# A change to a kernel

A Trainium2 kernel in Tile for eight cores. Each change is traced through the code before it is run; then its result is given, and at the end why.

## The inputs

From the reference program:

~~~python
D_MODEL = 2048
BATCH = 1
SEQ = 256
DEPTH = 1
GLA_HEADS = 4
GLA_DK = D_MODEL // 2 // GLA_HEADS
GLA_DV = D_MODEL // GLA_HEADS
GLA_QK_W = GLA_HEADS * GLA_DK
GLA_V_W = GLA_HEADS * GLA_DV
GLA_LOWRANK = 16
GLA_GATE_NORM = 16.0
GLA_CHUNK = 64
DIL_PATTERNS = ((128, 1), (512, 4), (2048, 16))
DIL_SLOTS = 8
DIL_HEAD_DIM = 128
DIL_W = DIL_SLOTS * DIL_HEAD_DIM
DIL_STEPS = 128
DIL_BLOCK = 128
N_DIL_HEADS = len(DIL_PATTERNS) * DIL_SLOTS
REL_BUCKETS = 32
REL_MAX_DIST = 2048
D_FF = -(-8 * D_MODEL // (3 * 256)) * 256
RMS_EPS = 1e-6
NEG_INF = -1e30
D_IN = 2 * GLA_QK_W + 2 * GLA_V_W + GLA_LOWRANK + 3 * len(DIL_PATTERNS) * DIL_W + 2 * D_MODEL
kernel_name = "hybrid_gla_dilated_gated_merge"
_first_inputs = setup_float32
_narrow_inputs = setup_float32
~~~

The reference program's inputs, by name, type and shape, before any split over the cores:

~~~text
x: bfloat16 [1, 256, 2048]
attn_norm: bfloat16 [1, 2048]
w_in: bfloat16 [1, 2048, 19472]
w_gk_up: bfloat16 [1, 16, 1024]
b_gk: bfloat16 [1, 1024]
gla_norm: bfloat16 [1, 512]
b_gate: bfloat16 [1, 4096]
w_branch_gla: bfloat16 [1, 2048, 2048]
w_branch_dil: bfloat16 [1, 1024, 2048]
w_out: bfloat16 [1, 2048, 2048]
ffn_norm: bfloat16 [1, 2048]
w_ffn_in: bfloat16 [1, 2048, 11264]
w_ffn_out: bfloat16 [1, 5632, 2048]
rel_bias: bfloat16 [32, 24]
final_norm: bfloat16 [2048]
~~~

## The kernel

This version passes the check below.

~~~python
import math
import ml_dtypes
import numpy as np
import concourse.bass as bass
from concourse import mybir
BF = mybir.dt.bfloat16
F32 = mybir.dt.float32
U8 = mybir.dt.uint8
ACTF = mybir.ActivationFunctionType
ALU = mybir.AluOpType
AX = mybir.AxisListType
PE = mybir.EngineType.PE
ENG = {PE, mybir.EngineType.DVE, mybir.EngineType.Activation, mybir.EngineType.Pool}
ALL = ("core_a", "core_b", "hbm")
HEAD = ("core_a", "core_b")
D = 2048
NK = D // 128
FF = 5632
FC = FF // 8
EPS = 1e-6
NEG = -1e30
OFF_K, OFF_V, OFF_G, OFF_LR, OFF_DIL = 1024, 2048, 4096, 6144, 6160
OFF_GA = OFF_DIL + 9 * 1024
OFF_GB = OFF_GA + 2048
DILS = (1, 4, 16)
def input_shard_spec():
    return {
        "w_gk_up": (None, None, HEAD),
        "b_gk": (None, HEAD),
        "gla_norm": (None, "hbm"),
        "w_branch_gla": (None, None, ALL),
        "w_branch_dil": (None, None, ALL),
        "w_out": (None, None, ALL),
        "ffn_norm": (None, ALL),
        "w_ffn_out": (None, None, ALL),
        "final_norm": (ALL,),
    }
def _bucket(dist):
    max_exact = 16
    d = np.maximum(dist, 1).astype(np.float64)
    large = max_exact + (np.log(d / max_exact) / math.log(2048 / max_exact) * 16).astype(np.int64)
    large = np.minimum(large, 31)
    return np.where(dist < max_exact, dist, large).astype(np.int32)
def _onehot():
    t = np.zeros((33, 3, 512), np.float32)
    y = np.arange(512)
    dist = 256 - y
    for g, dil in enumerate(DILS):
        ok = (dist >= 0) & (dist % dil == 0) & (dist <= 128 * dil)
        b = _bucket(np.clip(dist, 0, None))
        for i in range(512):
            t[b[i] if ok[i] else 32, g, i] = 1.0
    return t.reshape(33, 1536).astype(ml_dtypes.bfloat16)
def kernel(tc, ins, outs):
    nc = tc.nc
    out = outs[0]
    V, S, G, T, SY = nc.vector, nc.scalar, nc.gpsimd, nc.tensor, nc.sync
    pid = nc.partition_id()
    hd = pid // 2
    w_in = ins["w_in"][0].rearrange("(k p) c -> p k c", p=128)
    w_fi = ins["w_ffn_in"][0].rearrange("(k p) (t c) -> p k t c", p=128, t=2)
    x_in = ins["x"][0].rearrange("(t p) c -> p t c", p=128)
    c_onehot = nc.inline_tensor(_onehot(), name="c_onehot")
    ident_np = np.eye(128, dtype=np.float32)
    c_idb = nc.inline_tensor(ident_np.astype(ml_dtypes.bfloat16), name="c_idb")
    c_flip = nc.inline_tensor(np.ascontiguousarray(ident_np[::-1]).astype(ml_dtypes.bfloat16), name="c_flip")
    jj, ii = np.meshgrid(np.arange(128), np.arange(128), indexing="ij")
    am = ((jj <= ii) & (jj // 64 == ii // 64)).astype(np.uint8)
    c_am = nc.inline_tensor(np.concatenate([am, am], 1), name="c_am")
    bt_dram = nc.dram_tensor("bt_dram", [1, 1536], BF)
    from contextlib import ExitStack
    sync_dep = mybir.DependencyInfo(mybir.DependencyClass.Sync, mybir.DependencyReason.SCHED_ONLY)
    wq = []
    def wload(out_ap, in_ap, depth=4):
        ins_ = SY.dma_start(out=out_ap, in_=in_ap)
        wq.append(ins_.ins)
        while hold:
            tc.add_manual_dep(ins_.ins, hold.pop().name, sync_dep, reason="held until the exchange is out")
        if depth and len(wq) > depth:
            tc.add_manual_dep(ins_.ins, wq[-1 - depth].name, sync_dep, reason="bounded prefetch")
    hold = []
    def gate_after(i):
        hold.append(i.ins)
    fl = lambda ap: ap.rearrange("p a b -> p (a b)")
    GRP = [list(range(8))]
    HS = [slice(0, 128), slice(128, 256)]
    CH = [(0, 2), (2, 4), (4, 6)]
    es = ExitStack()
    with es:
        P = es.enter_context(tc.sbuf_pool(name="persist", bufs=1))
        WR = es.enter_context(tc.sbuf_pool(name="wreg", bufs=1))
        PS = es.enter_context(tc.psum_pool(name="ps", bufs=1))
        def psum(shape, dt=F32, tag="mm"):
            return PS.tile(shape, dt, name=tag, tag=tag, bufs={"mm": 3, "att": 3, "sc": 1}[tag])
        wQ = WR.tile([128, NK, 256], BF, name="wQ", offset=0)
        wD = WR.tile([128, NK, 1152], BF, name="wD", offset=8192)
        xr = WR.tile([128, 2, D], BF, name="xr", offset=45056)
        wV = WR.tile([128, NK, 256], BF, name="wV", offset=53248)
        wGo = WR.tile([128, NK, 256], BF, name="wGo", offset=61440)
        wF = WR.tile([128, NK, 2 * FC], BF, name="wF", offset=0)
        wX = WR.tile([128, 8, 6, 256], BF, name="wX", offset=45056)
        wG = P.tile([128, NK, 512], BF, name="wG")
        wBd = P.tile([128, 8, 256], BF, name="wBd")
        wBg = P.tile([128, NK, 256], BF, name="wBg")
        wO = P.tile([128, NK, 256], BF, name="wO")
        idb = P.tile([128, 128], BF, name="idb")
        idf = P.tile([128, 128], F32, name="idf")
        vecT = P.tile([128, 32], F32, name="vecT")
        halfb = P.tile([128, 4], F32, name="halfb")
        hgla = P.tile([128, 2], F32, name="hgla")
        hffn = P.tile([128, 2], F32, name="hffn")
        mhalf = P.tile([128, 2], F32, name="mhalf")
        ones_bf = P.tile([128, 1], BF, name="ones_bf")
        gfin = P.tile([128, 256], BF, name="gfin")
        xT = P.tile([128, 2, 256], F32, name="xT")
        xTg = P.tile([128, 2, 256], F32, name="xTg")
        tgate = P.tile([128, 4, 256], BF, name="tgate")
        t1 = P.tile([128, 2, 256], F32, name="t1")
        x1b = P.tile([128, 2, 256], BF, name="x1b")
        stats_all = P.tile([128, 8, 2], F32, name="stats_all")
        lr_all = P.tile([128, 256], BF, name="lr_all")
        qk_all = P.tile([128, 8, 2, 256], BF, name="qk_all")
        rx = P.tile([128, 9, 256], BF, name="rx")
        od_all = P.tile([128, 8, 256], BF, name="od_all")
        og_all = [P.tile([128, 8, 2, 128], BF, name=f"og_all{h}") for h in range(2)]
        cc1 = tc.collective(
            replica_groups=GRP,
            sems=7,
            shared_outs=[stats_all[:], lr_all[:], qk_all[:], rx[:, 0:8, :], od_all[:]] + [t[:] for t in og_all],
        )
        def sender(cc):
            sems = list(cc.sems)
            def send(dst, src, pat, how="repeat"):
                sm = sems.pop(0)
                cc.remote_dma_broadcast_einops(dst, src, remote_sem=sm, **{how: pat})
                cc.wait_inc(sm, 16, acquire=[dst])
            return send
        with tc.sbuf_pool(name="temps", bufs=1) as A, cc1 as cc, tc.manual_schedule(engines={PE}):
            send = sender(cc)
            hT = A.tile([128, NK, 256], BF, name="hT")
            f2k = lambda name, shape: A.tile(shape, F32, name=name, tag="f2k", bufs=5)
            def x_load(q):
                SY.dma_start(out=xr[:, :, q * 512 : q * 512 + 512], in_=x_in[:, :, q * 512 : q * 512 + 512])
            def col_load(dst, base, n, step, depth=4):
                for k0 in range(0, NK, step):
                    ks = slice(k0, k0 + step)
                    wload(dst[:, ks, :], w_in[:, ks, bass.ds(base, n)], depth)
            S.dma_start(out=idb[:], in_=c_idb[:, :])
            vecA = A.tile([16, 128], BF, name="vecA")
            S.dma_start(out=vecA[:], in_=ins["attn_norm"][0].rearrange("(r c) -> r c", c=128))
            x_load(0)
            x_load(1)
            wload(wQ[:, 0:8, :], w_in[:, 0:8, bass.ds(pid * 256, 256)])
            x_load(2)
            x_load(3)
            wload(wQ[:, 8:16, :], w_in[:, 8:16, bass.ds(pid * 256, 256)])
            wlr = A.tile([128, 2, 16], BF, name="wlr")
            SY.dma_start(out=wlr[:], in_=w_in[:, bass.ds(pid * 2, 2), OFF_LR : OFF_LR + 16])
            for c0, n, step in ((0, 256, 8), (256, 256, 8), (512, 256, 8), (768, 384, 4)):
                col_load(wD[:, :, c0 : c0 + n], pid * 1152 + OFF_DIL + c0, n, step)
            col_load(wV, pid * 256 + OFF_V, 256, 8)
            xo = A.tile([128, 2, 256], BF, name="xo")
            SY.dma_start(out=xo[:], in_=x_in[:, :, bass.ds(pid * 256, 256)])
            col_load(wGo, pid * 256 + OFF_G, 256, 8)
            for j, base in enumerate((OFF_GA, OFF_GB)):
                col_load(wG[:, :, j * 256 : j * 256 + 256], pid * 256 + base, 256, 8)
            V.memset(mhalf[:], -0.5)
            V.memset(ones_bf[:], 1.0)
            warm = A.tile([128, 128], BF, name="warm")
            V.memset(warm[:], 0.5)
            scm = f2k("scm", [128, 8, 64])
            G.memset(scm[:], 1.0)
            G.memset(scm[:, :, 0:1], 0.0)
            pw = psum([128, 128], tag="sc")
            for i in range(36):
                T.matmul(pw[:], lhsT=warm[:], rhs=warm[:], start=True, stop=True)
            pv = psum([128, 16], BF, tag="sc")
            T.transpose(pv[:], vecA[:], idb[0:16, 0:16])
            V.tensor_copy(vecT[:, 0:16], pv[:])
            def x_transpose(q4):
                pt = psum([128, 4, 256], BF, tag="mm")
                kt = q4 * 4
                for j in range(4):
                    for t in range(2):
                        T.transpose(pt[:, j, t * 128 : t * 128 + 128], xr[:, t, (kt + j) * 128 : (kt + j) * 128 + 128], idb[:])
                V.tensor_tensor(hT[:, kt : kt + 2, :], pt[:, 0:2, :], vecT[:, kt : kt + 2].unsqueeze(2).to_broadcast([128, 2, 256]), ALU.mult)
                for j in (2, 3):
                    S.activation(hT[:, kt + j, :], pt[:, j, :], ACTF.Copy, scale=vecT[:, kt + j : kt + j + 1])
            def proj(ps_ap, wt, ks=range(NK)):
                for kt in ks:
                    T.matmul(ps_ap, lhsT=wt(kt), rhs=hT[:, kt, :], start=kt == 0, stop=kt == NK - 1)
            def proj_tok(ps_ap, t, wt):
                for kt in range(NK):
                    T.matmul(ps_ap, lhsT=hT[:, kt, t * 128 : t * 128 + 128], rhs=wt(kt), start=kt == 0, stop=kt == NK - 1)
            pq = [psum([128, 256], tag="att") for _ in range(2)]
            x_transpose(0)
            x_transpose(1)
            def qk(ks):
                for d in range(2):
                    proj(pq[d][:], lambda kt: wQ[:, kt, d * 128 : d * 128 + 128], ks)
            qk(range(0, 4))
            x_transpose(2)
            qk(range(4, 8))
            x_transpose(3)
            V.tensor_copy(idf[:], idb[:])
            ss = A.tile([128, 2], F32, name="ss")
            junk = A.tile([128, 8, 256], BF, name="junk", tag="u4")
            junk2 = A.tile([128, 8, 256], BF, name="junk2", tag="z4")
            S.activation(fl(junk[:]), xr[:, 0, :], ACTF.Square, accum_out=ss[:, 0:1])
            V.scalar_tensor_tensor(fl(junk2[:]), xr[:, 1, :], 1.0, xr[:, 1, :], ALU.mult, ALU.mult, accum_out=ss[:, 1:2])
            hown = A.tile([128, 2, 256], BF, name="hown")
            V.tensor_copy(hown[:], hT[:, bass.ds(pid * 2, 2), :])
            ms = A.tile([128, 2], F32, name="ms")
            V.tensor_scalar(ms[:], ss[:], 1.0 / D, EPS, ALU.mult, ALU.add)
            rs = A.tile([128, 2], F32, name="rs")
            G.tensor_tensor(rs[:], ms[:], mhalf[:], ALU.pow)
            qk(range(8, 16))
            qk_sb = A.tile([128, 2, 256], BF, name="qk_sb")
            S.copy(qk_sb[:, 0, :], pq[0][:])
            V.tensor_copy(qk_sb[:, 1, :], pq[1][:])
            send(qk_all[:], qk_sb[:], "R p v f -> S p R v f")
            plr = psum([16, 256], tag="att")
            for j in range(2):
                T.matmul(plr[:], lhsT=wlr[:, j, :], rhs=hown[:, j, :], start=j == 0, stop=j == 1)
            lr = A.tile([16, 256], BF, name="lr")
            V.tensor_copy(lr[:], plr[:])
            send(lr_all[:], lr[:], "R p f -> S (R p) f")
            wgk = A.tile([128, 256], BF, name="wgk")
            for r in range(8):
                G.dma_start(out=wgk[r * 16 : r * 16 + 16, :], in_=ins["w_gk_up"][0])
            vecs = A.tile([10, 128], BF, name="vecs")
            G.dma_start(out=vecs[8:10, :], in_=ins["b_gk"][0].rearrange("(r c) -> r c", c=128))
            G.dma_start(out=vecs[0:2, :], in_=ins["gla_norm"][0].rearrange("(r c) -> r c", c=128))
            G.dma_start(out=vecs[2:4, :], in_=ins["ffn_norm"][0].rearrange("(r c) -> r c", c=128))
            bgv = ins["b_gate"][0].rearrange("(t r c) -> t r c", t=2, c=128)
            G.dma_start(out=vecs[4:6, :], in_=bgv[0, bass.ds(pid * 2, 2), :])
            G.dma_start(out=vecs[6:8, :], in_=bgv[1, bass.ds(pid * 2, 2), :])
            rbt = A.tile([33, 3], BF, name="rbt")
            G.memset(rbt[:], NEG)
            rbv = ins["rel_bias"].rearrange("b (g s) -> b g s", s=8)
            G.dma_start(out=rbt[0:32, :].unsqueeze(2), in_=rbv[:, :, bass.ds(pid, 1)])
            onehot = A.tile([33, 1536], BF, name="onehot")
            G.dma_start(out=onehot[:], in_=c_onehot[:, :])
            flip = A.tile([128, 128], BF, name="flip")
            G.dma_start(out=flip[:], in_=c_flip[:, :])
            amask = A.tile([128, 2, 128], U8, name="amask")
            G.dma_start(out=fl(amask[:]), in_=c_am[:, :])
            prx = psum([128, 2, 128], tag="sc")
            for t in range(2):
                T.matmul(prx[:, t, :], lhsT=rs[:, t : t + 1].to_broadcast([128, 128]), rhs=idf[:], start=True, stop=True)
            rbx = A.tile([128, 1, 256], F32, name="rbx")
            V.tensor_copy(rbx[:, 0, :], fl(prx[:]))
            rbx2 = rbx[:].to_broadcast([128, 2, 256])
            us = A.tile([128, 8, 256], BF, name="us", tag="u4")
            def unit_out(i, pd):
                dst = rx[:, 8, :] if i == 8 else us[:, bass.ds((pid + i) % 8, 1), :].rearrange("p a b -> p (a b)")
                V.tensor_tensor(dst, pd[:], rbx[:, 0, :], ALU.mult)
            def unit(i):
                pd = psum([128, 256])
                proj(pd[:], lambda kt: wD[:, kt, i * 128 : i * 128 + 128])
                unit_out(i, pd)
            pd2 = [psum([128, 256]) for _ in range(2)]
            for ks in (range(0, 8), range(8, 16)):
                for i in range(2):
                    proj(pd2[i][:], lambda kt: wD[:, kt, i * 128 : i * 128 + 128], ks)
            for i in range(2):
                unit_out(i, pd2[i])
            pv2 = psum([128, 10], BF, tag="sc")
            T.transpose(pv2[:], vecs[:], idb[0:10, 0:10])
            V.tensor_copy(vecT[:, 16:26], pv2[:])
            V.tensor_scalar(halfb[:], vecT[:, 20:24], 0.5, None, ALU.mult)
            V.tensor_scalar(hgla[:], vecT[:, 16:18], 0.5, None, ALU.mult)
            V.tensor_scalar(hffn[:], vecT[:, 18:20], 0.5, None, ALU.mult)
            unit(2)
            pg = psum([128, 2, 256], tag="att")
            for d in range(2):
                T.matmul(pg[:, d, :], lhsT=wgk[:, d * 128 : d * 128 + 128], rhs=lr_all[:], start=True, stop=True)
            gl = f2k("gl", [128, 2, 256])
            V.tensor_tensor(gl[:], pg[:], rbx2, ALU.mult)
            t_abs = f2k("t_abs", [128, 512])
            for d in range(2):
                S.activation(t_abs[:, d * 256 : d * 256 + 256], gl[:, d, :], ACTF.Abs, bias=vecT[:, 24 + d : 25 + d])
            S.activation(t_abs[:], t_abs[:], ACTF.Exp, scale=-1.0)
            S.activation(t_abs[:], t_abs[:], ACTF.Ln, bias=1.0)
            for d in range(2):
                V.tensor_scalar(gl[:, d, :], gl[:, d, :], vecT[:, 24 + d : 25 + d], 0.0, ALU.add, ALU.min)
            V.tensor_tensor(t_abs[:], fl(gl[:]), t_abs[:], ALU.subtract)
            unit(3)
            bcum = f2k("bcum", [128, 512])
            V.tensor_tensor_scan(bcum[:], fl(scm[:]), t_abs[:], 0.0, ALU.mult, ALU.add)
            eb = f2k("eb", [128, 2, 256])
            S.activation(fl(eb[:]), bcum[:], ACTF.Exp, scale=1.0 / 16)
            enb = f2k("enb", [128, 2, 256])
            S.activation(fl(enb[:]), bcum[:], ACTF.Exp, scale=-1.0 / 16)
            unit(4)
            brow = A.tile([1, 3, 512], BF, name="brow")
            for g in range(3):
                pr = psum([1, 512], tag="att")
                T.matmul(pr[:], lhsT=rbt[:, g : g + 1], rhs=onehot[:, g * 512 : g * 512 + 512], start=True, stop=True)
                S.copy(brow[:, g, :], pr[:])
            G.dma_start(out=bt_dram[:, :], in_=fl(brow[:]))
            BT = A.tile([128, 3, 256], BF, name="BT")
            G.dma_start(out=BT[:], in_=bass.AP(bt_dram, 1, [[1, 128], [512, 3], [1, 256]]))
            ebr = f2k("ebr", [128, 2, 256])
            V.scalar_tensor_tensor(ebr[:], eb[:], 1.0 / 16, rbx2, ALU.mult, ALU.mult)
            G.tensor_tensor(enb[:], enb[:], rbx2, ALU.mult)
            qe = A.tile([128, 2, 256], BF, name="qe")
            V.tensor_tensor(qe[:], qk_all[:, bass.ds(hd, 1), :, :].rearrange("p a b c -> p (a b) c"), ebr[:], ALU.mult)
            unit(5)
            ke = A.tile([128, 2, 256], BF, name="ke")
            V.tensor_tensor(ke[:], qk_all[:, bass.ds(hd + 4, 1), :, :].rearrange("p a b c -> p (a b) c"), enb[:], ALU.mult)
            kte = A.tile([128, 8, 64], BF, name="kte")
            ebc = eb[:].rearrange("p d (c i) -> p (d c) i", i=64)
            V.tensor_tensor(kte[:], ke[:].rearrange("p d (c i) -> p (d c) i", i=64), ebc[:, :, 63:64].to_broadcast([128, 8, 64]), ALU.mult)
            unit(6)
            unit(7)
            send(rx[:, 0:8, :], us[:], "R p S f -> S p R f", "rearrange")
            unit(8)
            for hk in range(2):
                ks = slice(hk * 8, hk * 8 + 8)
                wload(wBg[:, ks], ins["w_branch_gla"][0].rearrange("(k p) c -> p k c", p=128)[:, ks])
            wload(wBd[:], ins["w_branch_dil"][0].rearrange("(k p) c -> p k c", p=128))
            for hk in range(2):
                ks = slice(hk * 8, hk * 8 + 8)
                wload(wO[:, ks], ins["w_out"][0].rearrange("(k p) c -> p k c", p=128)[:, ks])
            for k4 in range(0, NK, 4):
                ks = slice(k4, k4 + 4)
                wload(wF[:, ks, 0:256], w_fi[:, ks, 0, bass.ds(pid * FC + 64, 256)])
                wload(wF[:, ks, 704:1024], w_fi[:, ks, 1, bass.ds(pid * FC, 320)])
            pvv = psum([128, 2, 256])
            v_sb = A.tile([128, 2, 256], BF, name="v_sb")
            for t in range(2):
                proj_tok(pvv[:, t, :], t, lambda kt: wV[:, kt, :])
            for t in range(2):
                S.activation(v_sb[:, t, :], pvv[:, t, :], ACTF.Copy, scale=rs[:, t : t + 1])
            zz = A.tile([128, 9, 256], BF, name="zz", tag="z4")
            sc = 128.0**-0.5
            for b in (0, 1, 3, 4, 6, 7, 2, 5, 8):
                idx = (b + 9 - (pid < b) * 1 + (pid == b - 1) * (9 - b)) % 9 if b else 0
                src = rx[:, 0, :] if b == 0 else rx[:, bass.ds(idx, 1), :].rearrange("p a b -> p (a b)")
                if b % 3 == 0:
                    V.tensor_scalar(zz[:, b, :], src, sc, None, ALU.mult)
                else:
                    V.tensor_copy(zz[:, b, :], src)
            p_n = [None, None]
            def scores(qi):
                nj = 128 * (qi + 1)
                psc = psum([128, 4, 256], tag="sc")
                for g in range(3):
                    T.matmul(psc[:, g, 0:nj], lhsT=flip[:], rhs=BT[:, g, 256 - nj : 256], start=True, stop=False)
                    T.matmul(psc[:, g, 0:nj], lhsT=zz[:, 3 * g, qi * 128 : qi * 128 + 128], rhs=zz[:, 3 * g + 1, 0:nj], start=False, stop=True)
                mx = A.tile([128, 1], F32, name=f"mx{qi}")
                V.tensor_reduce(mx[:], psc[:, 0:3, 0:nj], AX.XY, ALU.max, negate=True)
                pe_ = A.tile([128, 3, nj], BF, name=f"p{qi}")
                ls = A.tile([128, 1], F32, name=f"ls{qi}")
                S.activation(pe_[:], psc[:, 0:3, 0:nj], ACTF.Exp, bias=mx[:], accum_out=ls[:])
                rl = A.tile([128, 1], F32, name=f"rl{qi}")
                V.reciprocal(rl[:], ls[:])
                V.tensor_scalar(fl(pe_[:]), fl(pe_[:]), rl[:], None, ALU.mult)
                p_n[qi] = pe_
            ktT = A.tile([128, 2, 256], BF, name="ktT")
            pkt = psum([128, 2, 256], BF, tag="att")
            ktef = kte[:].rearrange("p (d c) i -> p d (c i)", d=2)
            for t in range(2):
                for d in range(2):
                    T.transpose(pkt[:, t, d * 128 : d * 128 + 128], ktef[:, d, t * 128 : t * 128 + 128], idb[:])
            S.copy(fl(ktT[:]), fl(pkt[:]))
            att = A.tile([128, 2, 128], BF, name="att")
            G.memset(att[:], 0.0)
            pa = psum([128, 2, 128], tag="att")
            for t in range(2):
                for d in range(2):
                    T.matmul(pa[:, t, :], lhsT=ke[:, d, t * 128 : t * 128 + 128], rhs=qe[:, d, t * 128 : t * 128 + 128], start=d == 0, stop=d == 1)
            V.copy_predicated(att[:], amask[:], pa[:])
            scores(1)
            St = A.tile([128, 3, 2, 256], BF, name="St")
            def state(c):
                t, r0 = c // 2, (c % 2) * 64
                pst = psum([128, 2, 256], tag="att")
                for d in range(2):
                    T.matmul(
                        pst[:, d, :],
                        lhsT=ktT[r0 : r0 + 64, t, d * 128 : d * 128 + 128],
                        rhs=v_sb[r0 : r0 + 64, t, :],
                        start=True,
                        stop=True,
                    )
                if c == 0:
                    V.tensor_copy(fl(St[:, 0]), fl(pst[:]))
                else:
                    for d in range(2):
                        V.scalar_tensor_tensor(St[:, c, d], St[:, c - 1, d], ebc[:, d * 4 + c, 63:64], pst[:, d], ALU.mult, ALU.add)
            pgo = psum([128, 2, 256])
            proj(pgo[:, 0, :], lambda kt: wGo[:, kt, 0:128])
            scores(0)
            for c in range(3):
                state(c)
            pvt = psum([128, 2, 3, 128], BF, tag="att")
            for g in range(3):
                for t in range(2):
                    T.transpose(pvt[:, t, g, :], zz[:, 3 * g + 2, t * 128 : t * 128 + 128], idb[:])
            vd = A.tile([128, 2, 3, 128], BF, name="vd")
            S.copy(vd[:].rearrange("p a b c -> p (a b c)"), pvt[:].rearrange("p a b c -> p (a b c)"))
            proj(pgo[:, 1, :], lambda kt: wGo[:, kt, 128:256])
            ug = f2k("ug", [128, 2, 256])
            V.tensor_tensor(ug[:], pgo[:], rbx2, ALU.mult)
            tg = A.tile([128, 2, 256], BF, name="tg")
            S.activation(fl(tg[:]), fl(ug[:]), ACTF.Tanh, scale=0.5)
            sg = ug
            V.scalar_tensor_tensor(fl(sg[:]), fl(tg[:]), 1.0, fl(ug[:]), ALU.add, ALU.mult)
            ppt = psum([128, 9, 128], BF, tag="sc")
            pT = A.tile([128, 9, 128], BF, name="pT")
            for g in range(3):
                for jt in range(2):
                    T.transpose(ppt[:, 3 + g * 2 + jt, :], p_n[1][:, g, jt * 128 : jt * 128 + 128], idb[:])
            V.tensor_copy(fl(pT[:, 3:9, :]), fl(ppt[:, 3:9, :]))
            for g in range(3):
                T.transpose(ppt[:, g, :], p_n[0][:, g, :], idb[:])
            V.tensor_copy(pT[:, 0:3, :], ppt[:, 0:3, :])
            po = [psum([128, 2, 128], tag="att") for _ in range(2)]
            for t in range(2):
                for vt in range(2):
                    c0 = 2 * t
                    T.matmul(po[t][:, vt, :], lhsT=v_sb[:, t, vt * 128 : vt * 128 + 128], rhs=att[:, t, :], start=True, stop=False)
                    for c in (c0, c0 + 1):
                        if c == 0:
                            continue
                        for d in range(2):
                            T.matmul(
                                po[t][:, vt, (c % 2) * 64 : (c % 2) * 64 + 64],
                                lhsT=St[:, c - 1, d, vt * 128 : vt * 128 + 128],
                                rhs=qe[:, d, c * 64 : c * 64 + 64],
                                start=False,
                                stop=c == c0 + 1 and d == 1,
                            )
            sqo = A.tile([128, 2, 2, 128], BF, name="sqo")
            og1 = f2k("og1", [128, 2, 256])
            for t in range(2):
                S.activation(fl(sqo[:, t]), fl(po[t][:]), ACTF.Square)
                for vt in range(2):
                    V.scalar_tensor_tensor(
                        og1[:, vt, t * 128 : t * 128 + 128], po[t][:, vt, :], hgla[:, vt : vt + 1], sg[:, vt, t * 128 : t * 128 + 128], ALU.mult, ALU.mult
                    )
            pod = psum([128, 256], tag="att")
            for g in range(3):
                for jt in range(2):
                    T.matmul(pod[:, 128:256], lhsT=vd[:, jt, g, :], rhs=pT[:, 3 + g * 2 + jt, :], start=g == 0 and jt == 0, stop=g == 2 and jt == 1)
            for g in range(3):
                T.matmul(pod[:, 0:128], lhsT=vd[:, 0, g, :], rhs=pT[:, g, :], start=g == 0, stop=g == 2)
            od = A.tile([128, 256], BF, name="od")
            V.tensor_copy(od[:], pod[:])
            pss = psum([128, 2], tag="att")
            for t in range(2):
                for vt in range(2):
                    T.matmul(pss[:, t : t + 1], lhsT=sqo[:, t, vt, :], rhs=ones_bf[:], start=vt == 0, stop=vt == 1)
            st = A.tile([128, 2], F32, name="st")
            V.tensor_copy(st[:], pss[:])
            send(stats_all[:], st[:], "R p f -> S p R f")
            send(od_all[:], od[:], "R p f -> S p R f")
            def gate(j):
                pga = psum([128, 2, 256])
                for ct in range(2):
                    proj(pga[:, ct, :], lambda kt: wG[:, kt, j * 256 + ct * 128 : 128 + j * 256 + ct * 128])
                uga = f2k("uga", [128, 2, 256])
                V.tensor_tensor(uga[:], pga[:], rbx2, ALU.mult)
                for ct in range(2):
                    S.activation(tgate[:, 2 * j + ct, :], uga[:, ct, :], ACTF.Tanh, scale=0.5, bias=halfb[:, 2 * j + ct : 2 * j + ct + 1])
            gate(1)
            px = psum([128, 2, 256], BF, tag="att")
            for ct in range(2):
                for t in range(2):
                    T.transpose(px[:, ct, t * 128 : t * 128 + 128], xo[:, t, ct * 128 : ct * 128 + 128], idb[:])
            S.copy(fl(xT[:]), fl(px[:]))
            st2 = A.tile([128, 2, 1], F32, name="st2")
            hp = stats_all[:, bass.ds(hd * 2, 2), :].rearrange("p r t -> p t r")
            V.tensor_reduce(st2[:], hp, AX.X, ALU.add)
            st3 = A.tile([128, 2], F32, name="st3")
            V.tensor_scalar(st3[:], st2[:, :, 0], 1.0 / 512, EPS, ALU.mult, ALU.add)
            rg = A.tile([128, 2], F32, name="rg")
            G.tensor_tensor(rg[:], st3[:], mhalf[:], ALU.pow)
            prb = psum([128, 2, 128], tag="att")
            for t in range(2):
                T.matmul(prb[:, t, :], lhsT=rg[:, t : t + 1].to_broadcast([128, 128]), rhs=idf[:], start=True, stop=True)
            for t in range(2):
                og = A.tile([128, 2, 128], BF, name=f"og{t}")
                V.tensor_tensor(og[:], og1[:, :, HS[t]], prb[:, t : t + 1, :].to_broadcast([128, 2, 128]), ALU.mult)
                send(og_all[t][:], og[:], "R p v f -> S p R v f")
            for ct in range(2):
                V.tensor_scalar(xTg[:, ct, :], xT[:, ct, :], vecT[:, 18 + ct : 19 + ct], None, ALU.mult)
            gate(0)
        with tc.sbuf_pool(name="ffn", bufs=1, reuse_waits="tile") as Fp:
            m_all = [Fp.tile([128, 8, 2, 128], BF, name=f"m_all{h}") for h in range(2)]
            x1_all = [Fp.tile([128, 8, 2, 128], BF, name=f"x1_all{h}") for h in range(2)]
            sq_all = [Fp.tile([128, 8], F32, name=f"sq_all{h}") for h in range(2)]
            h_all = [[Fp.tile([128, 8, b - a, 128], BF, name=f"h_all{h}{a}") for a, b in CH] for h in range(2)]
            x2_all = [Fp.tile([128, 8], F32, name=f"x2s{h}") for h in range(2)]
            y_all = [Fp.tile([128, 8, 256], BF, name=f"y_all{h}") for h in range(2)]
            cc2 = tc.collective(
                replica_groups=GRP,
                sems=17,
                shared_outs=[t[:] for t in m_all + x1_all + sq_all] + [t[:] for hh in h_all for t in hh] + [t[:] for t in x2_all] + [t[:] for t in y_all],
                stream="ffn",
            )
            with cc2 as cc, tc.manual_schedule(engines=ENG):
                send = sender(cc)
                branch_gla_done = []
                def branch_dil(h):
                    pb = psum([128, 2, 128], tag="att")
                    for ct in range(2):
                        for k in range(8):
                            T.matmul(pb[:, ct, :], lhsT=wBd[:, k, ct * 128 : ct * 128 + 128], rhs=od_all[:, k, HS[h]], start=k == 0, stop=k == 7)
                    V.scalar_tensor_tensor(t1[:, :, HS[h]], tgate[:, 2:4, HS[h]], 1.0, pb[:], ALU.add, ALU.mult)
                def branch_gla(h):
                    pb = psum([128, 2, 128])
                    for ct in range(2):
                        for k in range(16):
                            T.matmul(pb[:, ct, :], lhsT=wBg[:, k, ct * 128 : ct * 128 + 128], rhs=og_all[h][:, k // 2, k % 2, :], start=k == 0, stop=k == 15)
                    t2 = Fp.tile([128, 2, 128], F32, name=f"t2{h}")
                    V.scalar_tensor_tensor(t2[:], tgate[:, 0:2, HS[h]], 1.0, pb[:], ALU.add, ALU.mult)
                    mm = Fp.tile([128, 2, 128], BF, name=f"mm{h}")
                    branch_gla_done.append(V.tensor_tensor(mm[:], t1[:, :, HS[h]], t2[:], ALU.add))
                    send(m_all[h][:], mm[:], "R p v f -> S p R v f")
                branch_dil(0)
                branch_gla(0)
                gate_after(branch_gla_done[0])
                for k4 in range(0, NK, 4):
                    ks = slice(k4, k4 + 4)
                    wload(wF[:, ks, 256:640], w_fi[:, ks, 0, bass.ds(pid * FC + 320, 384)])
                    wload(wF[:, ks, 1024:1408], w_fi[:, ks, 1, bass.ds(pid * FC + 320, 384)])
                wload(wF[:, :, 640:704], w_fi[:, :, 0, bass.ds(pid * FC, 64)])
                branch_dil(1)
                branch_gla(1)
                x1qs = []
                for h in range(2):
                    pb = psum([128, 2, 128])
                    for ct in range(2):
                        for k in range(16):
                            T.matmul(pb[:, ct, :], lhsT=wO[:, k, ct * 128 : ct * 128 + 128], rhs=m_all[h][:, k // 2, k % 2, :], start=k == 0, stop=k == 15)
                    xg = Fp.tile([128, 2, 128], BF, name=f"xg{h}")
                    for ct in range(2):
                        V.scalar_tensor_tensor(xg[:, ct, :], pb[:, ct, :], hffn[:, ct : ct + 1], xTg[:, ct, HS[h]], ALU.mult, ALU.add)
                    send(x1_all[h][:], xg[:], "R p v f -> S p R v f")
                    x1f = Fp.tile([128, 2, 128], F32, name=f"x1f{h}")
                    x1s = V.scalar_tensor_tensor(x1f[:], pb[:], 0.5, xT[:, :, HS[h]], ALU.mult, ALU.add)
                    x1q = Fp.tile([128, 2, 128], BF, name=f"x1q{h}")
                    S.activation(fl(x1q[:]), fl(x1f[:]), ACTF.Square)
                    S.copy(x1b[:, :, HS[h]], x1f[:])
                    x1qs.append(x1q)
                    if h == 1:
                        gate_after(x1s)
                        wfo = ins["w_ffn_out"][0]
                        for r in range(8):
                            wload(
                                wX[:, r, 0:5, :],
                                wfo[r * FC + 64 : r * FC + 704, :].rearrange("(j p) c -> p j c", p=128),
                            )
                        wload(wX[0:64, :, 5, :], wfo.rearrange("(r q) c -> q r c", q=FC)[0:64])
                        SY.dma_start(out=gfin[:], in_=ins["final_norm"][:].partition_broadcast(128))
                for h in range(2):
                    pq1 = psum([128, 1], tag="att")
                    for ct in range(2):
                        T.matmul(pq1[:], lhsT=x1qs[h][:, ct, :], rhs=ones_bf[:], start=ct == 0, stop=ct == 1)
                    q1 = Fp.tile([128, 1], F32, name=f"q1{h}")
                    S.copy(q1[:], pq1[:])
                    send(sq_all[h][:].unsqueeze(2), q1[:], "R p f -> S p R f")
                def ffn_in(h, ci, rb):
                    a, b = CH[ci]
                    hf = Fp.tile([128, b - a, 128], BF, name=f"hf{h}{a}")
                    if b == 6:
                        V.memset(hf[64:128, 1, :], 0.0)
                    for j in range(a, b):
                        pgu = psum([128, 2, 128])
                        if j < 5:
                            for q in range(2):
                                for k in range(NK):
                                    T.matmul(
                                        pgu[:, q, :],
                                        lhsT=wF[:, k, q * 768 + j * 128 : q * 768 + j * 128 + 128],
                                        rhs=x1_all[h][:, k // 2, k % 2, :],
                                        start=k == 0,
                                        stop=k == NK - 1,
                                    )
                            n = 128
                        else:
                            for k in range(NK):
                                T.matmul(pgu[:, 0, :], lhsT=wF[:, k, 640:768], rhs=x1_all[h][:, k // 2, k % 2, :], start=k == 0, stop=k == NK - 1)
                            n = 64
                        if rb is None:
                            r2 = Fp.tile([128, 1], F32, name=f"r2{h}")
                            V.tensor_reduce(r2[:], sq_all[h][:], AX.X, ALU.add)
                            V.tensor_scalar(r2[:], r2[:], 1.0 / D, EPS, ALU.mult, ALU.add)
                            r3 = Fp.tile([128, 1], F32, name=f"r3{h}")
                            G.tensor_tensor(r3[:], r2[:], mhalf[:, 0:1], ALU.pow)
                            prs = psum([128, 128], tag="att")
                            T.matmul(prs[:], lhsT=r3[:].to_broadcast([128, 128]), rhs=idf[:], start=True, stop=True)
                            rb = Fp.tile([128, 1, 128], F32, name=f"rb{h}")
                            S.copy(rb[:, 0, :], prs[:])
                        u = Fp.tile([128, 2, 128], F32, name="u", bufs=2)
                        th = Fp.tile([128, 128], F32, name="th", bufs=2)
                        if n == 128:
                            V.tensor_tensor(u[:], pgu[:], rb[:].to_broadcast([128, 2, 128]), ALU.mult)
                        else:
                            V.tensor_tensor(u[0:n, 0, :], pgu[0:n, 0, :], rb[0:n, 0, :], ALU.mult)
                            V.tensor_tensor(u[0:n, 1, :], pgu[n:128, 0, :], rb[n:128, 0, :], ALU.mult)
                        S.activation(th[0:n], u[0:n, 0, :], ACTF.Tanh, scale=0.5)
                        V.scalar_tensor_tensor(th[0:n], th[0:n], 1.0, u[0:n, 0, :], ALU.add, ALU.mult)
                        V.scalar_tensor_tensor(hf[0:n, j - a, :], th[0:n], 0.5, u[0:n, 1, :], ALU.mult, ALU.mult)
                    send(h_all[h][ci][:], hf[:], "R p v f -> S p R v f")
                    return rb
                rb = [None, None]
                for ci in range(3):
                    for h in range(2):
                        rb[h] = ffn_in(h, ci, rb[h])
                def ffn_out(pf_ap, h, c0, n, tag):
                    for ct in range(c0 // 128, (c0 + n) // 128):
                        T.matmul(pf_ap[:, ct * 128 - c0 : ct * 128 - c0 + 128], lhsT=x1b[:, ct, HS[h]], rhs=idb[:], start=ct == c0 // 128, stop=False, skip_group_check=True)
                    for ci, (a, b) in enumerate(CH):
                        for j in range(a, b):
                            m = 128 if j < 5 else 64
                            for r in range(8):
                                T.matmul(pf_ap, lhsT=h_all[h][ci][0:m, r, j - a, :], rhs=wX[0:m, r, j, c0 : c0 + n], start=False, stop=j == 5 and r == 7, skip_group_check=True)
                def tail_send(h, q, c0, n, pf, s2, last):
                    jk = Fp.tile([128, n], BF, name=f"jk{h}{q}")
                    S.activation(jk[:], pf[:], ACTF.Square, accum_out=s2[:, q : q + 1])
                    xw = Fp.tile([128, n], BF, name=f"xw{h}{q}")
                    if last:
                        if q:
                            V.tensor_tensor(s2[:, 0:1], s2[:, 0:1], s2[:, 1:2], ALU.add)
                        send(x2_all[h][:].unsqueeze(2), s2[:, 0:1], "R p f -> S p R f")
                    V.tensor_tensor(xw[:], pf[:], gfin[:, c0 : c0 + n], ALU.mult)
                    send(y_all[h][:, :, c0 : c0 + n], xw[:], "R p f -> S p R f")
                def finish(h):
                    r2 = Fp.tile([128, 1], F32, name=f"e2{h}")
                    V.tensor_reduce(r2[:], x2_all[h][:], AX.X, ALU.add)
                    V.tensor_scalar(r2[:], r2[:], 1.0 / D, EPS, ALU.mult, ALU.add)
                    r3 = Fp.tile([128, 1], F32, name=f"e3{h}")
                    G.tensor_tensor(r3[:], r2[:], mhalf[:, 0:1], ALU.pow)
                    for q in range(2):
                        y = fl(y_all[h][:, 4 * q : 4 * q + 4, :])
                        V.tensor_scalar(y, y, r3[:], None, ALU.mult)
                        SY.dma_start(out=out[0, HS[h], q * 1024 : q * 1024 + 1024], in_=y)
                s20 = Fp.tile([128, 1], F32, name="s20")
                s21 = Fp.tile([128, 2], F32, name="s21")
                pf0 = psum([128, 256])
                ffn_out(pf0[:], 0, 0, 256, 0)
                tail_send(0, 0, 0, 256, pf0, s20, True)
                pf1 = psum([128, 128])
                ffn_out(pf1[:], 1, 0, 128, 0)
                tail_send(1, 0, 0, 128, pf1, s21, False)
                finish(0)
                pf2 = psum([128, 128])
                ffn_out(pf2[:], 1, 128, 128, 1)
                tail_send(1, 1, 128, 128, pf2, s21, True)
                finish(1)
~~~

## The check

Each version is built for the chip and then run in the instruction-level simulator with its race detector on. The run must end, and the outputs must be finite and agree with the reference within bounds. A version can fail by a data race, a semaphore race, a deadlock, NaN or inf, wrong values, a read of memory that it has not written, or a refusal by the build. The simulator fills memory that was never written with NaN and refuses most reads of bytes that still belong to an earlier tile. Tile gives a tile its slot at its first write; tiles of one tag take their slots in the order in which the code first writes them, while other ready work may be reordered; a deadlock over slots is found when the kernel is built.

## Change 1, to the kernel above

~~~diff
--- before.py
+++ after.py
@@ -71,7 +71,7 @@
     from contextlib import ExitStack
     sync_dep = mybir.DependencyInfo(mybir.DependencyClass.Sync, mybir.DependencyReason.SCHED_ONLY)
     wq = []
-    def wload(out_ap, in_ap, depth=4):
+    def wload(out_ap, in_ap, depth=3):
         ins_ = SY.dma_start(out=out_ap, in_=in_ap)
         wq.append(ins_.ins)
         while hold:
@@ -135,13 +135,13 @@
                 cc.remote_dma_broadcast_einops(dst, src, remote_sem=sm, **{how: pat})
                 cc.wait_inc(sm, 16, acquire=[dst])
             return send
-        with tc.sbuf_pool(name="temps", bufs=1) as A, cc1 as cc, tc.manual_schedule(engines={PE}):
+        with tc.sbuf_pool(name="temps", bufs=1) as A, cc1 as cc, tc.manual_schedule(engines=ENG):
             send = sender(cc)
             hT = A.tile([128, NK, 256], BF, name="hT")
             f2k = lambda name, shape: A.tile(shape, F32, name=name, tag="f2k", bufs=5)
             def x_load(q):
                 SY.dma_start(out=xr[:, :, q * 512 : q * 512 + 512], in_=x_in[:, :, q * 512 : q * 512 + 512])
-            def col_load(dst, base, n, step, depth=4):
+            def col_load(dst, base, n, step, depth=3):
                 for k0 in range(0, NK, step):
                     ks = slice(k0, k0 + step)
                     wload(dst[:, ks, :], w_in[:, ks, bass.ds(base, n)], depth)
@@ -164,6 +164,21 @@
             col_load(wGo, pid * 256 + OFF_G, 256, 8)
             for j, base in enumerate((OFF_GA, OFF_GB)):
                 col_load(wG[:, :, j * 256 : j * 256 + 256], pid * 256 + base, 256, 8)
+            rbt = A.tile([33, 3], BF, name="rbt")
+            G.memset(rbt[:], NEG)
+            rbv = ins["rel_bias"].rearrange("b (g s) -> b g s", s=8)
+            G.dma_start(out=rbt[0:32, :].unsqueeze(2), in_=rbv[:, :, bass.ds(pid, 1)])
+            onehot = A.tile([33, 1536], BF, name="onehot")
+            G.dma_start(out=onehot[:], in_=c_onehot[:, :])
+            vecs = A.tile([10, 128], BF, name="vecs")
+            G.dma_start(out=vecs[8:10, :], in_=ins["b_gk"][0].rearrange("(r c) -> r c", c=128))
+            G.dma_start(out=vecs[0:2, :], in_=ins["gla_norm"][0].rearrange("(r c) -> r c", c=128))
+            G.dma_start(out=vecs[2:4, :], in_=ins["ffn_norm"][0].rearrange("(r c) -> r c", c=128))
+            bgv = ins["b_gate"][0].rearrange("(t r c) -> t r c", t=2, c=128)
+            G.dma_start(out=vecs[4:6, :], in_=bgv[0, bass.ds(pid * 2, 2), :])
+            G.dma_start(out=vecs[6:8, :], in_=bgv[1, bass.ds(pid * 2, 2), :])
+            wgk = A.tile([128, 256], BF, name="wgk")
+            G.dma_start(out=wgk[:].rearrange("(r p) f -> r p f", r=8), in_=ins["w_gk_up"][0].unsqueeze(0).to_broadcast([8, 16, 256]))
             V.memset(mhalf[:], -0.5)
             V.memset(ones_bf[:], 1.0)
             warm = A.tile([128, 128], BF, name="warm")
@@ -187,8 +202,11 @@
                 for j in (2, 3):
                     S.activation(hT[:, kt + j, :], pt[:, j, :], ACTF.Copy, scale=vecT[:, kt + j : kt + j + 1])
             def proj(ps_ap, wt, ks=range(NK)):
+                first = None
                 for kt in ks:
-                    T.matmul(ps_ap, lhsT=wt(kt), rhs=hT[:, kt, :], start=kt == 0, stop=kt == NK - 1)
+                    mi = T.matmul(ps_ap, lhsT=wt(kt), rhs=hT[:, kt, :], start=kt == 0, stop=kt == NK - 1)
+                    first = first or mi
+                return first
             def proj_tok(ps_ap, t, wt):
                 for kt in range(NK):
                     T.matmul(ps_ap, lhsT=hT[:, kt, t * 128 : t * 128 + 128], rhs=wt(kt), start=kt == 0, stop=kt == NK - 1)
@@ -225,32 +243,10 @@
             lr = A.tile([16, 256], BF, name="lr")
             V.tensor_copy(lr[:], plr[:])
             send(lr_all[:], lr[:], "R p f -> S (R p) f")
-            wgk = A.tile([128, 256], BF, name="wgk")
-            for r in range(8):
-                G.dma_start(out=wgk[r * 16 : r * 16 + 16, :], in_=ins["w_gk_up"][0])
-            vecs = A.tile([10, 128], BF, name="vecs")
-            G.dma_start(out=vecs[8:10, :], in_=ins["b_gk"][0].rearrange("(r c) -> r c", c=128))
-            G.dma_start(out=vecs[0:2, :], in_=ins["gla_norm"][0].rearrange("(r c) -> r c", c=128))
-            G.dma_start(out=vecs[2:4, :], in_=ins["ffn_norm"][0].rearrange("(r c) -> r c", c=128))
-            bgv = ins["b_gate"][0].rearrange("(t r c) -> t r c", t=2, c=128)
-            G.dma_start(out=vecs[4:6, :], in_=bgv[0, bass.ds(pid * 2, 2), :])
-            G.dma_start(out=vecs[6:8, :], in_=bgv[1, bass.ds(pid * 2, 2), :])
-            rbt = A.tile([33, 3], BF, name="rbt")
-            G.memset(rbt[:], NEG)
-            rbv = ins["rel_bias"].rearrange("b (g s) -> b g s", s=8)
-            G.dma_start(out=rbt[0:32, :].unsqueeze(2), in_=rbv[:, :, bass.ds(pid, 1)])
-            onehot = A.tile([33, 1536], BF, name="onehot")
-            G.dma_start(out=onehot[:], in_=c_onehot[:, :])
             flip = A.tile([128, 128], BF, name="flip")
             G.dma_start(out=flip[:], in_=c_flip[:, :])
             amask = A.tile([128, 2, 128], U8, name="amask")
             G.dma_start(out=fl(amask[:]), in_=c_am[:, :])
-            prx = psum([128, 2, 128], tag="sc")
-            for t in range(2):
-                T.matmul(prx[:, t, :], lhsT=rs[:, t : t + 1].to_broadcast([128, 128]), rhs=idf[:], start=True, stop=True)
-            rbx = A.tile([128, 1, 256], F32, name="rbx")
-            V.tensor_copy(rbx[:, 0, :], fl(prx[:]))
-            rbx2 = rbx[:].to_broadcast([128, 2, 256])
             us = A.tile([128, 8, 256], BF, name="us", tag="u4")
             def unit_out(i, pd):
                 dst = rx[:, 8, :] if i == 8 else us[:, bass.ds((pid + i) % 8, 1), :].rearrange("p a b -> p (a b)")
@@ -263,8 +259,22 @@
             for ks in (range(0, 8), range(8, 16)):
                 for i in range(2):
                     proj(pd2[i][:], lambda kt: wD[:, kt, i * 128 : i * 128 + 128], ks)
+            prx = psum([128, 2, 128], tag="sc")
+            for t in range(2):
+                T.matmul(prx[:, t, :], lhsT=rs[:, t : t + 1].to_broadcast([128, 128]), rhs=idf[:], start=True, stop=True)
+            rbx = A.tile([128, 1, 256], F32, name="rbx")
+            V.tensor_copy(rbx[:, 0, :], fl(prx[:]))
+            rbx2 = rbx[:].to_broadcast([128, 2, 256])
             for i in range(2):
                 unit_out(i, pd2[i])
+            brow = A.tile([1, 3, 512], BF, name="brow")
+            for g in range(3):
+                pr = psum([1, 512], tag="att")
+                T.matmul(pr[:], lhsT=rbt[:, g : g + 1], rhs=onehot[:, g * 512 : g * 512 + 512], start=True, stop=True)
+                S.copy(brow[:, g, :], pr[:])
+            G.dma_start(out=bt_dram[:, :], in_=fl(brow[:]))
+            BT = A.tile([128, 3, 256], BF, name="BT")
+            G.dma_start(out=BT[:], in_=bass.AP(bt_dram, 1, [[1, 128], [512, 3], [1, 256]]))
             pv2 = psum([128, 10], BF, tag="sc")
             T.transpose(pv2[:], vecs[:], idb[0:10, 0:10])
             V.tensor_copy(vecT[:, 16:26], pv2[:])
@@ -293,17 +303,9 @@
             enb = f2k("enb", [128, 2, 256])
             S.activation(fl(enb[:]), bcum[:], ACTF.Exp, scale=-1.0 / 16)
             unit(4)
-            brow = A.tile([1, 3, 512], BF, name="brow")
-            for g in range(3):
-                pr = psum([1, 512], tag="att")
-                T.matmul(pr[:], lhsT=rbt[:, g : g + 1], rhs=onehot[:, g * 512 : g * 512 + 512], start=True, stop=True)
-                S.copy(brow[:, g, :], pr[:])
-            G.dma_start(out=bt_dram[:, :], in_=fl(brow[:]))
-            BT = A.tile([128, 3, 256], BF, name="BT")
-            G.dma_start(out=BT[:], in_=bass.AP(bt_dram, 1, [[1, 128], [512, 3], [1, 256]]))
             ebr = f2k("ebr", [128, 2, 256])
             V.scalar_tensor_tensor(ebr[:], eb[:], 1.0 / 16, rbx2, ALU.mult, ALU.mult)
-            G.tensor_tensor(enb[:], enb[:], rbx2, ALU.mult)
+            V.tensor_tensor(enb[:], enb[:], rbx2, ALU.mult)
             qe = A.tile([128, 2, 256], BF, name="qe")
             V.tensor_tensor(qe[:], qk_all[:, bass.ds(hd, 1), :, :].rearrange("p a b c -> p (a b) c"), ebr[:], ALU.mult)
             unit(5)
@@ -372,6 +374,8 @@
                 for d in range(2):
                     T.matmul(pa[:, t, :], lhsT=ke[:, d, t * 128 : t * 128 + 128], rhs=qe[:, d, t * 128 : t * 128 + 128], start=d == 0, stop=d == 1)
             V.copy_predicated(att[:], amask[:], pa[:])
+            pgo = psum([128, 2, 256])
+            proj(pgo[:, 0, :], lambda kt: wGo[:, kt, 0:128])
             scores(1)
             St = A.tile([128, 3, 2, 256], BF, name="St")
             def state(c):
@@ -390,8 +394,6 @@
                 else:
                     for d in range(2):
                         V.scalar_tensor_tensor(St[:, c, d], St[:, c - 1, d], ebc[:, d * 4 + c, 63:64], pst[:, d], ALU.mult, ALU.add)
-            pgo = psum([128, 2, 256])
-            proj(pgo[:, 0, :], lambda kt: wGo[:, kt, 0:128])
             scores(0)
             for c in range(3):
                 state(c)
@@ -457,10 +459,20 @@
             V.tensor_copy(st[:], pss[:])
             send(stats_all[:], st[:], "R p f -> S p R f")
             send(od_all[:], od[:], "R p f -> S p R f")
+            def late_f(k4):
+                ks = slice(k4, k4 + 4)
+                wload(wF[:, ks, 256:640], w_fi[:, ks, 0, bass.ds(pid * FC + 320, 384)])
+                wload(wF[:, ks, 1024:1408], w_fi[:, ks, 1, bass.ds(pid * FC + 320, 384)])
             def gate(j):
                 pga = psum([128, 2, 256])
                 for ct in range(2):
-                    proj(pga[:, ct, :], lambda kt: wG[:, kt, j * 256 + ct * 128 : 128 + j * 256 + ct * 128])
+                    gmm = proj(pga[:, ct, :], lambda kt: wG[:, kt, j * 256 + ct * 128 : 128 + j * 256 + ct * 128])
+                    if ct == 0:
+                        gate_after(gmm)
+                        late_f(8 - 8 * j)
+                        late_f(12 - 8 * j)
+                        if j == 0:
+                            wload(wF[:, :, 640:704], w_fi[:, :, 0, bass.ds(pid * FC, 64)])
                 uga = f2k("uga", [128, 2, 256])
                 V.tensor_tensor(uga[:], pga[:], rbx2, ALU.mult)
                 for ct in range(2):
@@ -522,12 +534,6 @@
                     send(m_all[h][:], mm[:], "R p v f -> S p R v f")
                 branch_dil(0)
                 branch_gla(0)
-                gate_after(branch_gla_done[0])
-                for k4 in range(0, NK, 4):
-                    ks = slice(k4, k4 + 4)
-                    wload(wF[:, ks, 256:640], w_fi[:, ks, 0, bass.ds(pid * FC + 320, 384)])
-                    wload(wF[:, ks, 1024:1408], w_fi[:, ks, 1, bass.ds(pid * FC + 320, 384)])
-                wload(wF[:, :, 640:704], w_fi[:, :, 0, bass.ds(pid * FC, 64)])
                 branch_dil(1)
                 branch_gla(1)
                 x1qs = []
~~~

### Trace

1. The diff, hunk by hunk.
- `wload` and `col_load` default depth goes from 4 to 3 (SP queue, `wq`).
- The first block's `manual_schedule` goes from `{PE}` to `ENG`.
- `rbt`, `onehot`, `vecs` and `wgk` loads move ahead of the memsets. The eight `wgk` DMAs become one DMA with a 3-D view.
- `proj` returns its first matmul.
- `prx`/`rbx` (tag `sc`) move behind the `pd2` matmuls.
- `brow`/`pr`/`BT` (tag `att`) move ahead of `pv2`.
- The `enb` multiply moves from Pool to Vector.
- `pgo` (tag `mm`) and its first half move ahead of `scores(1)`.
- `late_f` and the 640:704 load of `wF` move into `gate`. The old loads in block two go.

2. Depth 3. `if depth and len(wq) > depth` with `wq[-1 - depth]`: the fourth wload has len 4 and depends on index -4, the first one. Every edge points to an earlier DMA, so no cycle can form. The data edges are untouched.

3. Can program order on four engines lock up over slots? This needs a first write standing ahead of the last reader of the tile whose slot it takes. `f2k` has five slots: scm 0, gl 1, t_abs 2, bcum 3, eb 4. `enb` needs a free slot; `scm` was last read by the scan that writes `bcum`, earlier in the code. `ebr` needs one more; `gl` was last read by the subtract. `ug` takes 2, free since the scan. `og1` takes 3, since bcum's last reader is the `enb` Exp. The first `uga` needs a free slot; `eb` is last read through `ebc` in `state(2)`, earlier. The second `uga` needs one too; `enb` is last read for `ke`. No first write waits on later code.

4. Tag `att`, three banks: pq0, pq1, plr, pr0, pr1, pr2, pg, pkt, pa, pst and so on. pr0 needs the `S.copy(qk_sb[:, 0, :], pq[0][:])`, and pr1 needs the Vector copy of pq[1]. pr2 needs the `lr` copy. pg needs the first `brow` copy. All stand earlier. Near the end, po0, po1 and pod are live, and `pss` needs po0, whose readers are `sqo` and `og1`, both ahead of it.

5. Tag `sc`, one slot of two banks (psc is 4·256·4 = 4096 bytes): pw, pv, prx, pv2, psc, psc, ppt. prx is read by `V.tensor_copy(rbx[:, 0, :], ...)` before pv2's transpose. Tag `mm`: four pt tiles, two pd2, units 2 to 8, pvv, pgo, pga, pga. pgo now lives through both `scores` calls, but they use `sc`, and no other `mm` tile begins until `gate(1)`. The total is 3 + 3 + 2 = 8 banks.

6. Are moved names defined before use? `unit_out` reads `rbx` only when called, and its first call is after the new `rbx` lines. `rbx2` is defined before `gl`. `brow` needs `rbt` and `onehot`, both loaded earlier. `vecs` rows 0 to 9 are all still written before pv2. `ones_bf` and `mhalf` keep their memsets ahead of their readers.

7. The Pool queue now holds, among others, the rbt memset, DMAs, scm, rs, flip, amask, the bt_dram store, the BT load, the att memset and rg. The store waits for `brow`, which waits for `pr` and its loads, none of which needs later Pool work. `BT` still follows the store in code and reads the same DRAM tensor. The seven sends still match `sems=7`, and their order is unchanged on every core, so no core waits for a send that stands behind its own wait.

8. `V.tensor_tensor(enb[:], enb[:], rbx2, ALU.mult)`: both inputs are float32 in SBUF, full partitions and same start quadrant. The in-place element order is identical. This is legal.

9. `late_f`. `gate(1)` runs 8-8=0 and 12-8=4; `gate(0)` runs 8 and 12, then 640:704. The columns of `wF` are 0:256, 704:1024, 256:640, 1024:1408 and 640:704, all 1408 for k 0 to 15. Does an early write hit live weights? `wF` spans 0 to 16·1408·2 = 45056, covering `wQ` and `wD` (8192 + 36864 = 45056). `wD` is last read in `unit(8)`, and the first `wF` loads already stand behind it. `wG` is in `persist`, so the gate matmuls lose nothing. The held load depends on gate's first matmul, which needs only older loads, so no cycle arises. `branch_gla_done` remains defined.

10. The new `wgk` DMA: `out=wgk[:].rearrange("(r p) f -> r p f", r=8)`. `wgk` is [128, 256] bf16 in SBUF. The view has dims r: step 16 partitions, count 8; p: step 1 partition, count 16; f: step 1, count 256. Source: `[16, 256]` broadcast to [8, 16, 256], steps 0, 256, 1. Could r and p fold into one 128-partition dim? On the source no: it steps 0 then 256, which is no single step.

11. The Trainium skill's DMA page ("Rules for kernel authors") names this form, an SBUF-side pattern whose non-leading dim steps whole partitions. The generator takes the partition from dim 0 only and applies the later steps inside that partition's row. Here p = 1 would land 512 bytes further in partition 0, outside wgk's 512-byte row, and p = 15 lands at 7680 bytes. Only partitions 0, 16, …, 112 would be written at the proper place. The exemption for a destination walked through a shape register has no support in this line, since all its offsets are static. The removed loop, `wgk[r * 16 : r * 16 + 16, :]`, had the partition in dim 0 alone, so it did not meet the rule.

12. Consequence: `T.matmul(pg[:, d, :], lhsT=wgk[:, ...], rhs=lr_all[:])` contracts all 128 partitions. If addressed as the chip does, 120 partitions of `wgk` are unwritten at that read, and other tiles get foreign bytes. If the form is checked, the kernel is refused as an operand that the addressing rules exclude. If the pattern is taken flat, the values are right. The printed lines do not show which treatment applies.

13. Remaining: `gate_after(gmm)` uses `i.ins` on a matmul result, as is done on Vector results. `first or mi` keeps the first trip's object. `pgo` needs `wGo`, whose loads were issued well before and depend on no score.

14. Weighing: the reordering, slots, `wF` loads and semaphores close. The one fault is the `wgk` destination view, an operand outside the partition rule on every schedule. It is met at build as a refusal if enforced, and otherwise as unwritten bytes at the `pg` matmul. The forecast is a refusal, with real room for a pass should the view be taken flat.

Verdict before the run: the build refuses it (chance of passing: 42 in 100).

### Result

The version read memory that it had not written, or went out of bounds.

~~~text
concourse.bass_interp.WorkerFailure: Worker process crashed during simulation: 1 (exit code 1), 2 (exit code 1), 3 (exit code 1), 4 (exit code 1), 5 (exit code 1), 6 (exit code 1), 7 (exit code 1), 8 (exit code 1)
Worker 1 raised ValueError: wgk_193: access pattern [[4096, 8], [1, 4096]] at element offset 0, with 2-byte elements, spans bytes [0, 8192) of each partition, counted from the tensor's first byte there, but the tensor's bytes there are [0, 512). On trn2 a run past the end does not wrap into the next partition: it lands on whatever is allocated after the tensor in the same one. Keep the access inside the tensor, or allocate one tensor that covers the whole range
(The other workers' errors are in this exception's `raised`, and on stderr.)
~~~

## Trying a fix

Steps 10 to 12 found this. The `wgk` view `(r p) f -> r p f` became `[[4096, 8], [1, 4096]]`, where 4096 elements are 16 rows of 256 and span 8192 bytes of a 512-byte row. A repair needs dim 0 alone stepping partitions, hence eight DMAs.

~~~diff
--- before.py
+++ after.py
@@ -179,5 +179,6 @@
             G.dma_start(out=vecs[6:8, :], in_=bgv[1, bass.ds(pid * 2, 2), :])
             wgk = A.tile([128, 256], BF, name="wgk")
-            G.dma_start(out=wgk[:].rearrange("(r p) f -> r p f", r=8), in_=ins["w_gk_up"][0].unsqueeze(0).to_broadcast([8, 16, 256]))
+            for r in range(8):
+                G.dma_start(out=wgk[r * 16 : r * 16 + 16, :], in_=ins["w_gk_up"][0])
             V.memset(mhalf[:], -0.5)
             V.memset(ones_bf[:], 1.0)
~~~

Each of the eight destinations covers 16 partitions and stays within 512 bytes of its row, so the span error should go, and all 128 partitions are written before the `pg` matmul. The loads keep their early place. The remaining risk is a fault hidden by the early crash: an ordering fault around the `wF` loads in `gate`. The slot and offset counts close, so a pass is likely. Chance of passing: 85 in 100.

The patched version passed the check.

The pass confirms that the eight row-block DMAs cure the addressing and that the crash hid no second fault in the simulator; the patched version was not run on a chip. The patch gives up the merge into one DMA and keeps the loads' early place on the Pool queue. The other hunks passed together, and none was tested alone.

## Why change 1 failed

The deciding rule is in the Trainium skill's DMA page: only dim 0 selects partitions, and later dims run on inside the partition's row. Before the change, each of the eight `wgk` loads took its own row block, so the repeat over `r` was in the Python loop and never in the destination's pattern.

A chip would meet the same fault. By that rule the form builds, runs and puts data into unrelated SBUF bytes (measured on trn2). The other 120 partitions of `wgk` would also lack their weights (this kernel was not run on a chip).

The trace in hindsight. The forecast of a refusal by the build was wrong, though steps 10 and 11 found the right line and the right addresses.

Step 12 then left three treatments open, and step 14 chose a refusal by the build without support. The same DMA rule that step 11 used says the form "Builds and runs but mis-addresses", and that the vendor compiler rejects only the plain transposed form. A pattern running past its tensor inside a partition is likewise said to build and run. That pointed to an access out of bounds when the DMA executes.

Step 12's flat reading with right values contradicts the rule too, so the 42% chance of passing was too generous.

Steps 12 and 14 also placed the alternative failure at the `pg` matmul, on unwritten bytes. The overrun belongs to the DMA itself, which comes earlier. Step 3's conclusion and the bank and `wF` counts in steps 4, 5 and 9 hold on recount.

To carry over. When several DMAs into or out of SBUF row blocks are merged through a view such as `(r p) f -> r p f`, check that only dim 0 steps partitions and compare the bytes of the later dims with the tensor's bytes per partition. Only a destination walked through a DGE shape register may step partitions in later dims. Where the later dims merge into one run past the row, as `[1, 4096]` does here, expect the simulator to report it when the DMA runs, and expect no refusal by the build.
